# A change to a kernel

A Trainium2 kernel in raw Bass. Each change is traced through the code before it is run; then its result is given, and at the end why.

## The inputs

From the reference program:

~~~python
D_MODEL = 1024
BATCH = 1
SEQ = 512
DEPTH = 2
CTX_LEN = 256
GRID_W = 64
EPS = 1e-6
ROPE_BASE = 10000.0
D_FF = 4 * D_MODEL
GDN_HEADS = 4
GDN_DK = 128
GDN_DV = 128
GDN_CHUNK = 64
CONV_W = 5
MLA_HEADS = 4
MLA_Q_RANK = 256
MLA_KV_RANK = 128
MLA_NOPE = 64
MLA_ROPE = 32
MLA_DV = 64
Q_BLOCK = 128
HG_HEADS = 4
HG_DK = 128
HG_DV = 64
HG_CHUNK = 32
D_MIX = GDN_HEADS * GDN_DV + MLA_HEADS * MLA_DV + HG_HEADS * HG_DV
IN_SIZES = (GDN_HEADS * GDN_DK, GDN_HEADS * GDN_DK, GDN_HEADS * GDN_DV, GDN_HEADS * GDN_DV, 2 * GDN_HEADS, 2 * GDN_HEADS,
            MLA_Q_RANK, MLA_KV_RANK, MLA_ROPE,
            HG_HEADS * HG_DK, HG_HEADS * HG_DK, HG_HEADS * HG_DK, HG_HEADS * HG_DV, HG_HEADS * HG_DV)
D_IN = sum(IN_SIZES)
kernel_name = "hybrid_gdn_mla_hgrn2_dit_block"
F32 = jnp.float32
~~~

The reference program's inputs, by name, type and shape:

~~~text
x: float32 [1, 512, 1024]
c: float32 [1, 1024]
ctx: float32 [1, 256, 1024]
c_ctx: float32 [1024]
w_ada: float32 [2, 1024, 6144]
b_ada: float32 [2, 6144]
norm_mix_pre: float32 [2, 1024]
norm_mix_post: float32 [2, 1024]
norm_mlp_pre: float32 [2, 1024]
norm_mlp_post: float32 [2, 1024]
w_in: float32 [2, 1024, 4528]
w_out: float32 [2, 1024, 1024]
gdn_conv: float32 [2, 5, 1536]
gdn_a_log: float32 [2, 2, 4]
gdn_dt_bias: float32 [2, 2, 4]
gdn_norm: float32 [2, 128]
mla_q_norm: float32 [2, 256]
mla_kv_norm: float32 [2, 128]
mla_w_uq: float32 [2, 256, 384]
mla_w_ukv: float32 [2, 128, 512]
hgrn_lb_logits: float32 [2, 2, 512]
hgrn_norm: float32 [2, 64]
w_mlp1: float32 [2, 1024, 4096]
w_mlp2: float32 [2, 4096, 1024]
~~~

## The kernel

This version passes the check below. Parts that the changes do not touch are left out, as marked.

~~~python
import numpy as np
import concourse.bass as bass
from concourse import mybir
from contextlib import ExitStack
D, SEQ, CTX, DEPTH = 1024, 512, 256, 2
TOK = CTX + SEQ
KB = D // 128
FF = 4 * D
FB = FF // 128
CONV_W = 5
NC = TOK // 128
NCC = CTX // 128
# ... lines 13 to 33 left out
NSLOT = 3
# ... lines 35 to 37 left out
UNITS = ([("norm0", 0)] + [("qkv", i) for i in range(6)] + [("ba", 0), ("qkv", 6), ("qkv", 7), ("bat", 0), ("qkv", 8), ("qkv", 9), ("gcum", 0)]
         + [("l2", i) for i in range(4)] + [("qkv", 10)] + [("l2", i) for i in range(4, 8)] + [("qkv", 11)]
         + [("gate", i) for i in range(4)] + [("grms", i) for i in range(4)]
# ... lines 41 to 46 left out
SQUARES = ([("norm0", i) for i in range(8)] + [("l2", i) for i in range(8)] + [("grms", i) for i in range(4)]
# ... lines 48 to 50 left out
def number(table, layer, what, i=0):
    return layer * len(table) + table.index((what, i))
PROJ = ([("qkv", 0), ("qkv", 1), ("qkv", 2), ("ba", 0), ("qkv", 3), ("qkv", 4), ("qkv", 5)]
        + [("gate", 0), ("gate", 1), ("hq", 0), ("hq", 1)] + [("hf", i) for i in range(4)] + [("hi", 0), ("hgate", 0)]
        + [("ckv", 0), ("cq", 0)])
SUMS = ("norm0", "l2", "grms", "hrms", "cqsum", "ckvsum", "norm1", "norm2", "norm3")
ROOTS = [u for u in UNITS if u[0] in SUMS]
NOT_SUMS = [u for u in UNITS if u[0] not in SUMS]
def out_number(layer, what, i=0):
    return number(NOT_SUMS, layer, what, i) + 1
def trunk_program(nc, x, ctx, c, c_ctx, w_ada, b_ada, norm_mix_pre, norm_mix_post, norm_mlp_pre, norm_mlp_post,
# ... lines 62 to 67 left out
    with stack:
# ... lines 69 to 79 left out
        Y, Y_r = both("mixed", [128, KB, TOK])
        R, R_r = both("region", [128, 8, 4 * TOK])
        ring, ring_r = both("weights", [128, NSLOT, 2048])
# ... lines 83 to 90 left out
        S, S_r = both("state", [128, 4, 512])
# ... lines 92 to 106 left out
        def tokens(ap, lo=0):
            return ap[:, CTX + lo:CTX + TOK]
        def blocks(area):
            return R[:, area, :].rearrange("p (h t) -> p h t", t=TOK)
        def chunks(area):
            return R[:, area, :].rearrange("p (c h d) -> p c h d", c=NC, h=H)
        Yf = Y[:, :, :].rearrange("p a b -> p (a b)")
        Xf = X[:, :, :].rearrange("p a b -> p (a b)")
        def in_chunks(ap):
            return ap.rearrange("p (c h d) -> p c h d", c=NC, h=H)
        qT, kT, vT = blocks(0), blocks(1), blocks(5)
        vtok, ktok = chunks(6), chunks(5)
        NT, att = chunks(6), (chunks(7), chunks(3))
        decay0, decay1 = chunks(3), chunks(2)
        first_off = chunks(2)
        def heads(ap):
            return ap.rearrange("p (h d) -> p h d", h=H)
        INV = [in_chunks(Yf[:, 4 * TOK * d:4 * TOK * (d + 1)]) for d in range(2)]
        TT = [in_chunks(Xf[:, 4 * TOK * (1 - d):4 * TOK * (2 - d)]) for d in range(2)]
        def alternate(area, first, ci, s, h=None):
            tensor, part = area.tensor, area.ap[0]
            inner = [(2 * s, 64 // s), (4 * TOK + s, 2), (1, s)]
            offset = area.offset + first + 512 * ci
            if h is None:
                return bass.AP(tensor, offset, [part, (128, H)] + inner)
            return bass.AP(tensor, offset + 128 * h, [part] + inner)
        def inverse_alternate(ci, s, h=None):
            return alternate(Yf[:, :], 0, ci, s, h)
        def TT_alternate(ci, s, h=None):
            return alternate(Xf[:, :], 0, ci, s, h)
        def by_blocks(ap, s):
            return ap.rearrange("p (h n e r) -> p h n e r", h=H, e=2, r=s)
        SIZES = (2, 4, 8, 16, 32)
        def square_buffer(what, i, n):
            if what in ("norm0", "norm3"):
                return Y[:, i, :]
            if what in ("norm1", "norm2"):
# ... lines 144 to 150 stand in the diff
            if what == "l2":
                return Y[:, 4 + r % 4, :]
            if what == "grms":
                return blocks(2)[:, r % 4, :]
            n = r % root_buffers(what)
            return R[:, 7, TOK * n:TOK * (n + 1)]
        zpad = [Xf[:, 4 * TOK + i * 776:4 * TOK + i * 776 + 774] for i in range(2)]
        cacc = [R[:, 7, i * 776:i * 776 + 770] for i in range(2)]
        Sf = S[:, :, :].rearrange("p a b -> p (a b)")
        zlast, clast, decay_rows = Sf[:, 0:774], Sf[:, 776:1546], Sf[0:48, 1600:1728]
        gcum_held = R[:, 7, 1600:1792]
        Rb = R[:, :, :].rearrange("p a b -> p (a b)").rearrange("p (k t) -> p k t", t=TOK)
        Rb_r = R_r[:, :, :].rearrange("p a b -> p (a b)").rearrange("p (k t) -> p k t", t=TOK)
        hid_high, hid, hid_low = Rb_r[:, 0:8, :], Rb[:, 8:16, :], Rb_r[:, 8:16, :]
        w_high = [R_r[:, :, :].rearrange("p a b -> p (a b)")[:, 16 * TOK + 2048 * i:16 * TOK + 2048 * (i + 1)] for i in range(2)]
        q_high = [Rb_r[:, b, :] for b in (8, 9, 10, 11, 16, 17, 18, 19)]
        q_low = [Rb_r[:, b, :] for b in (24, 25, 26, 27)] + [Y_r[:, b, :] for b in range(4)]
        p_high = [X_r[:, (b + 4) % 8, :] for b in range(KB)]
        p_low = [Hm_r[:, b, :] for b in range(KB)]
        def proj_width(s):
            return 1024 if PROJ[s][0] in ("ba", "ckv") else 2048
        def proj_high(s):
            if s < 7:
                z = R_r[:, 3, 0:2048] if s % 2 else S_r[:, :, :].rearrange("p a b -> p (a b)")
            elif s < 17:
                z = S_r[:, :, :].rearrange("p a b -> p (a b)") if s % 2 else R_r[:, 7, 0:2048]
            else:
# ... lines 178 to 184 stand in the diff
        W = [chunks(4)[:, i] for i in range(NC)]
        kend = [piece(4), piece(5)]
        def lhs(ci, d):
            return chunks(3)[:, 2 * (ci % 3) + d]
        def new_values(d, n):
            return piece(2 * d + n % 2)
        def s_of(d, n):
            return chunks(4)[:, 3 * d + n % 3]
        beta, la, g_, gl, eg, egl, kd, neg, both_beta = (gd[:, i, :].rearrange("p (c d h) -> p c d h", c=NC, d=2) for i in range(9))
        pair_beta = ba[:, :, 0:4]
        def order(d):
            return list(range(NC)) if d == 0 else list(range(NCC))[::-1] + list(range(NCC, NC))[::-1]
        mask_in = sem("mask_in")
        ada_in = [sem(f"ada_in{i}") for i in range(2 * ADA_FIRST)]
        ada_out, ada_row, ada_tr, ada_read = sem("ada_out"), sem("ada_row"), sem("ada_transposed"), sem("ada_read")
        rows_clear = sem("rows_clear")
        rows1_in, vT1_ready = sem("rows1_in"), sem("vecT1_ready")
        const_in, rows_in, vec_in, rope_in = sem("const_in"), sem("rows_in"), sem("vec_in"), sem("rope_in")
        x_in = [sem(f"x_in{i}") for i in range(3)]
        w_in_s = [sem(f"w_loaded{i}") for i in range(NSLOT)]
        w_used = sem("w_used")
        gemm_out, gemm_evac = sem("gemm_out"), sem("gemm_evac")
        sq_ready, sq_used, rs_ready, rs_used = sem("sq_ready"), sem("sq_used"), sem("rs_ready"), sem("rs_used")
        xT_ready, xT_evac, vT_ready = sem("xT_ready"), sem("xT_evac"), sem("vecT_ready")
        consts_ready, vecs_ready, cs_ready, mods_ready = sem("consts_ready"), sem("vecs_ready"), sem("cs_ready"), sem("mods_ready")
        sel_ready = sem("sel_ready")
        x_ready, xn_ready, h_ready = sem("x_ready"), sem("xn_ready"), sem("h_ready")
        nr_ready, scaled = sem("normed_ready"), sem("mlp_scaled")
        pads_ready, conv_done, silu_done, l2_done = sem("pads_ready"), sem("conv_done"), sem("silu_done"), sem("l2_done")
        la_a, la_v, la_ready, gs_a, gs_v, gs_ready = (sem(n) for n in ("ba_exps", "ba_sums", "la_ready", "g_split", "g_diff", "g_ready"))
        lhs_ready, spans_out, spans_exp, p1_out, p1_done = (sem(n) for n in ("lhs_ready", "spans_out", "spans_exp", "p1_out", "p1_done"))
        rows_out, rows_copied, rows_kept, decays_in = (sem(n) for n in ("decay_rows_out", "decay_rows_copied", "decay_rows_kept", "decays_in"))
        pair_ready = sem("pair_ready")
        diag_a, diag_p, nt_ready, first_w, first_t, first_u = (
            sem(n) for n in ("diagonals_act", "diagonals_pool", "nt_ready", "first_w", "first_t", "first_u"))
        r1_out, w_ready, qt_out, qt_copied, q_out, u_ready = (
# ... lines 221 to 239 left out
        y_ready, cn_ready, rope_done, kr_copied = sem("y_ready"), sem("cn_ready"), sem("rope_done"), sem("kr_copied")
# ... lines 241 to 243 left out
        out_high_ready, out_low_ready, y_parts_early, y_parts_late = (
            sem(n) for n in ("out_high_ready", "out_low_ready", "y_parts_early", "y_parts_late"))
        w_high_ready, w_low_ready, h_low_ready, sum_ready = (
            sem(n) for n in ("w_high_ready", "w_low_ready", "h_low_ready", "sum_ready"))
        dve_step, act_step, pool_step = sem("dve_step"), sem("act_step"), sem("pool_step")
        block = stack.enter_context(nc.Block())
        def lo_of(l):
            return 0 if l < DEPTH - 1 else CTX
        def chunks_out(l):
            return [ci for ci in range(NC) if ci * 128 >= lo_of(l)]
# ... lines 254 to 286 left out
        def slot(l, what, i=0):
            return LOADS.index((l, what, i)) % NSLOT
# ... lines 289 to 302 left out
        QH, KH, VT = blocks(1), blocks(2), R[:, 3, 0:NC * 256].rearrange("p (c e) -> p c e", c=NC)
        KROT = R[:, 3, 3 * TOK:3 * TOK + SEQ]
        COS, SIN = R[:, 7, 2 * TOK:2 * TOK + SEQ], R[:, 7, 2 * TOK + SEQ:2 * TOK + 2 * SEQ]
        P_ = [R[:, 4, 0:TOK], R[:, 4, TOK:2 * TOK]]
        PT = [R[:, 4, 2 * TOK:3 * TOK], R[:, 4, 3 * TOK:4 * TOK], R[:, 0, 2 * TOK:3 * TOK], R[:, 0, 3 * TOK:4 * TOK]]
        HQ, HV, HGT = blocks(0), R[:, 1, 0:NC * 256].rearrange("p (c e) -> p c e", c=NC), R[:, 1, 2 * TOK:4 * TOK].rearrange("p (b t) -> p b t", b=2)
        HK, HF, QF = (blocks(2), blocks(4)), (blocks(3), blocks(5)), (blocks(6), blocks(0))
        HATT = chunks(7)
        PAIR_TOK = 256
        def decays(d, lv):
# ... lines 313 to 315 left out
            if lv == 1:
                at = Y[:, 4:6, :].rearrange("p a b -> p (a b)")
            else:
                end = 4 * TOK - 24 - n
                at = R[:, 3 if d == 0 else 5, end - n:end]
            return at.rearrange("p (h n) -> p h n", h=H)
# ... lines 322 to 328 left out
        ada_first = R[:, 1:7, :].rearrange("p a b -> p (a b)")[:, 0:2 * ADA_FIRST * 2048].rearrange("p (i n) -> p i n", n=2048)
        @block.sync
        def _(sp):
# ... lines 332 to 339 left out
            for l in range(DEPTH):
                for n, (_, what, i) in [(n, load) for n, load in enumerate(LOADS) if load[0] == l]:
# ... lines 342 to 352 left out
                    if (what, i) == ("ada", ADA_GDN_AT[l] + 7):
# ... lines 354 to 358 left out
                        for d, area in ((1, 2), (0, 3)):
                            sp.dma_start(R[:, area, :].rearrange("p (c n) -> p c n", c=NC),
# ... lines 361 to 384 left out
                    if what == "ba":
                        dst = ring[:, n % NSLOT, 0:KB * 128].rearrange("p (k n) -> p k n", k=KB)
# ... lines 387 to 391 left out
                    elif what == "uq":
                        dst = ring[:, n % NSLOT, 0:1024].rearrange("p (k h n) -> p k h n", k=2, h=H)
# ... lines 394 to 398 left out
                    else:
                        sp.dma_start(ring[:, n % NSLOT, 0:ks * wide].rearrange("p (k n) -> p k n", k=ks),
                                     src.rearrange("(k p) n -> p k n", p=128)).then_inc(w_in_s[n % NSLOT], 16)
            ot = R[:, 0:2, :].rearrange("p a b -> p (a b)")
# ... lines 403 to 406 left out
        rows = R[:, 0, 0:512].rearrange("p (a b) -> p a b", b=128)
        def load_rows(eng, l, arrived_sem):
            for t, at, src in ((0, V_BADA, b_ada[l]), (0, V_MIXPRE, norm_mix_pre[l]), (0, V_MIXPOST, norm_mix_post[l]),
# ... lines 410 to 412 left out
                eng.dma_start(rows[at:at + n, 2 * l + t, :], src.rearrange("(r f) -> r f", f=128)).then_inc(arrived_sem, 16)
# ... lines 414 to 420 left out
        def _(pool):
            count = [0]
            def link(ins):
                count[0] += 1
                ins.then_inc(pool_step, 1)
                pool.wait_ge(pool_step, count[0])
            pool.wait_ge(rows_clear, 1)
            load_rows(pool, 1, rows1_in)
            for l in range(DEPTH):
# ... lines 430 to 441 left out
                def weigh(ci):
                    for d in range(2):
                        last = times_columns(lhs(ci, d), strict[d], columns(la, ci, d))
                    last.then_inc(lhs_ready, 1)
                pool.wait_ge(la_ready, l + 1)
                pool.wait_ge(gemm_out, out_number(l, "qkv", 9))
                for ci in range(3):
                    weigh(ci)
                pool.wait_ge(l2_done, 8 * (l + 1))
                for ci in range(NC):
                    times_columns(INV[1][:, ci], ident, columns(beta, ci, 1)).then_inc(diag_p, 1)
                    if ci + 3 < NC:
                        pool.wait_ge(spans_out, base + ci + 1)
                        weigh(ci + 3)
                pool.wait_ge(decays_in, 32 * (l + 1))
                for ci in outs:
                    cc = slice(128 * ci, 128 * ci + 128)
                    pool.wait_ge(p1_out, base + ci + 1)
                    link(nc.gpsimd.tensor_tensor(decay1[:, ci], decay1[:, ci], qT[:, :, cc], ALU.mult))
                    nc.gpsimd.tensor_tensor(qT[:, :, cc], qT[:, :, cc], decay0[:, ci], ALU.mult).then_inc(qd_ready, 1)
                pool.wait_ge(qd_ready, outs_before(l + 1))
                pool.wait_ge(p1_done, base + NC)
                for ci in outs:
                    link(nc.gpsimd.tensor_tensor(att[1][:, ci], att[0][:, ci], tri[1].unsqueeze(1).to_broadcast([128, H, 128]), ALU.mult))
                    nc.gpsimd.tensor_tensor(att[0][:, ci], att[0][:, ci], tri[0].unsqueeze(1).to_broadcast([128, H, 128]), ALU.mult).then_inc(att_ready, 1)
                for n in range(NC):
                    for d in range(2 if n < NC - 1 else 0):
                        if n:
                            pool.wait_ge(u_out[d], (NC - 1) * l + n)
                        else:
                            pool.wait_ge(tok_evac, 2 * NC * l + NC + order(d)[0] + 1)
                            pool.wait_ge(c1_out, NC * (l + 1))
                        if n == 1:
                            pool.wait_ge(tok_evac, 2 * NC * (l + 1))
                        ci = order(d)[n]
                        nc.gpsimd.tensor_tensor(kend[d], ktok[:, ci], columns(kd, ci, d), ALU.mult).then_inc(kend_ready[d], 1)
# ... lines 478 to 498 stand in the diff
        @block.tensor
        def _(pe):
            mm, tr = nc.tensor.matmul, nc.tensor.transpose
            def arrived(l, what, i=0):
                n = LOADS.index((l, what, i))
                pe.wait_ge(w_in_s[n % NSLOT], landed(n))
                return ring[:, n % NSLOT, :]
            def free_pair(l, what, i=0):
                n = number(UNITS, l, what, i)
                if n >= 4:
                    pe.wait_ge(gemm_evac, n - 3)
                return pair(n)
            def streams(lo):
                return ([(0, CTX)] if lo == 0 else []) + [(CTX, TOK)]
            def project(dst, w, rhs, ks, m0, m, lo=0):
                for k in range(ks):
                    for a, b in streams(lo):
                        last = mm(dst[0:m, CTX + a:CTX + b], w[:, k, m0:m0 + m], rhs[:, k, a:b], start=(k == 0), stop=(k == ks - 1))
                return last
            def parts(l, what, i=0):
                s = PROJ.index((what, i))
                pe.wait_ge(proj_low_ready, len(PROJ) * l + s + 1)
                return (z.rearrange("p (k n) -> p k n", k=KB) for z in (proj_high(s), ring_r[:, slot(l, what, i), 0:proj_width(s)]))
            def products(dst, high, low, k, m, r_high, r_low, lo=0):
                for w, r in ((high, r_high), (low, r_high), (high, r_low)):
                    for a, b in streams(lo):
                        last = mm(dst[:, CTX + a:CTX + b], w[:, k, m], r[k][:, a:b],
                                  start=(k == 0 and w is high and r is r_high), stop=(k == KB - 1 and r is r_low))
                return last
            def gemm_parts(l, what, load, units, r_high, r_low, lo=0, r_ready=None):
                high, low = parts(l, what, load)
                dst = [free_pair(l, what, u) for u in units]
                if r_ready is None:
                    for j, u in enumerate(units):
                        for k in range(KB):
                            last = products(dst[j], high, low, k, slice(128 * (u % 2), 128 * (u % 2) + 128), r_high, r_low, lo)
# ... lines 535 to 598 left out
            def ada_finish(p, first):
                g = ADA_FIRST + p // 2
                ada_columns(g, ring[:, ada_load(p + 1) % NSLOT, :], 4 * (p - first))
            for l in range(DEPTH):
                lo = lo_of(l)
# ... lines 604 to 795 left out
                for u in range(4):
                    sum_squares(l, "grms", u, 1, ones, lo)
# ... lines 798 to 901 left out
                pe.wait_ge(rope_done, 5 * (l + 1))
# ... lines 903 to 906 left out
                    a = ATT0[l] + i
                    if i >= 2:
                        pe.wait_ge(pe_ready, a - 1)
                    dst = ps[:, 2 * (i % 2):2 * (i % 2) + 2, :].rearrange("p a b -> p (a b)")
                    for s0, s1 in ([(0, CTX)] if qt < NCC else [(0, CTX), (CTX, TOK)]):
                        last = mm(dst[:, CTX + s0:CTX + s1], QH[0:96, h, 128 * qt:128 * qt + 128], KH[0:96, h, s0:s1], start=True, stop=True)
                    last.then_inc(sc_out, 1)
                def output(p):
                    qt, h0 = steps[2 * p]
                    nk = NCC if qt < NCC else NC
                    pe.wait_ge(pt_ready, ATT0[l] + 2 * p + 2)
                    if p >= 2:
                        pe.wait_ge(pv_evac, ATT0[l] // 2 + p - 1)
                    for ck in range(nk):
                        for e in range(2):
                            h = h0 + e
                            last = mm(ps[64 * e:64 * e + 64, 6 + p % 2, 0:128], VT[:, ck, 64 * h:64 * h + 64],
                                      PT[(2 * p + e) % 4][:, 128 * ck:128 * ck + 128], start=(ck == 0), stop=(ck == nk - 1))
                    last.then_inc(pv_out, 1)
                scores(0)
                scores(1)
                for i, (qt, h) in enumerate(steps):
                    a, nk = ATT0[l] + i, (NCC if qt < NCC else NC)
                    if i + 2 < len(steps):
                        scores(i + 2)
                    pe.wait_ge(p_ready, a + 1)
                    if i >= 1:
                        pe.wait_ge(pt_ready, a)
                    dst = ps[:, 4:6, :].rearrange("p a b -> p (a b)")
                    for ck in range(nk):
                        last = tr(dst[:, CTX + 128 * ck:CTX + 128 * ck + 128], P_[i % 2][:, 128 * ck:128 * ck + 128], ident)
                    last.then_inc(pt_out, 1)
                    if i >= 2 and i % 2 == 0:
                        output(i // 2 - 1)
                output(len(steps) // 2 - 1)
                pe.wait_ge(pv_evac, ATT0[l + 1] // 2)
# ... lines 943 to 951 stand in the diff
                        m = slice(128 * (u % 2), 128 * (u % 2) + 128)
                        for k in (0, 1, 2, 3, 6, 7, 4, 5):
                            if u == 0 and k in (4, 5):
                                pe.wait_ge(y_parts_late, 2 * l + k - 3)
                            for w, part_of in ((high, "low"), (high, "high"), (low, "high")):
                                r = Y_r[:, k, :] if part_of == "low" else y_high[k]
                                for a, b in streams(lo):
                                    last = mm(dst[:, CTX + a:CTX + b], w[:, k, m], r[:, a:b],
                                              start=(k == 0 and part_of == "low"), stop=(k == 5 and w is low))
                        last.then_inc(gemm_out, 1)
                sum_added(l, "norm1", ones, lo)
                sum_squares(l, "norm2", 0, KB, ones, lo)
                for j in range(32):
                    what, i = mlp_load(j)
                    pe.wait_ge(w_low_ready, 32 * l + j + 1)
                    high = w_high[j % 2].rearrange("p (k n) -> p k n", k=KB)
                    low = ring_r[:, slot(l, what, i), :].rearrange("p (k n) -> p k n", k=KB)
                    if j == 0:
                        dst = [free_pair(l, what, u) for u in range(2)]
                        for k in range(KB):
                            pe.wait_ge(h_low_ready, 8 * l + k + 1)
                            for u in range(2):
                                for w, part, r in ((high, "low", Hm_r), (high, "high", Y_r), (low, "high", Y_r)):
                                    for a, b in streams(lo):
                                        last = mm(dst[u][:, CTX + a:CTX + b], w[:, k, 128 * u:128 * u + 128], r[:, k, a:b],
                                                  start=(k == 0 and part == "low"), stop=(k == KB - 1 and w is low))
                                if k == KB - 1:
                                    last.then_inc(gemm_out, 1)
                        continue
                    for u in (2 * i, 2 * i + 1):
                        dst = free_pair(l, what, u)
                        m = slice(128 * (u % 2), 128 * (u % 2) + 128)
                        for k in range(KB):
                            if what == "mlp2" and u % 8 == 0:
                                pe.wait_ge(hid_ready, FB * l + u + k + 1)
                            r_high, r_low = (Y_r[:, k, :], Hm_r[:, k, :]) if what == "mlp1" else (hid_high[:, k, :], hid_low[:, k, :])
# ... lines 988 to 1002 left out
        def _(act):
            af = nc.scalar.activation
            count = [0]
            def link(ins):
                count[0] += 1
                ins.then_inc(act_step, 1)
                act.wait_ge(act_step, count[0])
# ... lines 1010 to 1022 left out
            def roots_used(n):
# ... lines 1024 to 1031 left out
                if what in ("grms", "hrms"):
                    return y_ready, 6 * l + i + 1 + (4 if what == "hrms" else 0)
# ... lines 1034 to 1049 left out
            def proj_high_part(l, s):
# ... lines 1051 to 1054 left out
                af(proj_high(s), ring[:, n % NSLOT, 0:proj_width(s)], ACT.Copy).then_inc(proj_high_ready, 1)
            def out_high_part(l, i):
                n = LOADS.index((l, "out", i))
                act.wait_ge(w_in_s[n % NSLOT], landed(n))
                af(out_w_high[i], ring[:, n % NSLOT, :], ACT.Copy).then_inc(out_high_ready, 1)
            def high_part(l, j):
# ... lines 1061 to 1064 left out
                af(w_high[j % 2], ring[:, n % NSLOT, :], ACT.Copy).then_inc(w_high_ready, 1)
            def take_and_square(l, what, norm, lo):
                for b in range(KB):
# ... lines 1068 to 1072 left out
                    if what == "out" and b in (0, 3):
                        out_high_part(l, 2 if b == 0 else 3)
                    if b == KB - 2:
                        high_part(l, 0)
            def modulate(l, w, A, B):
                if w == 0:
                    act.wait_ge(mods_ready, l + 1)
                for b in range(KB):
                    act.wait_ge(xn_ready, 8 * (2 * l + w) + b + 1)
                    for a, e, s in segments(0 if w == 0 else lo_of(l)):
# ... lines 1083 to 1100 left out
            def ada_group(p):
                ada_rows(ADA_FIRST + p // 2, ring[:, ada_load(p + 1) % NSLOT, :], 6)
            act.wait_ge(xT_evac, 2 * NC)
            for l in range(DEPTH):
                lo = lo_of(l)
# ... lines 1106 to 1239 left out
                for u in range(4):
                    square(l, "grms", u, Y[:, u, lo:], lo)
                root_tables()
                inverse_roots(l, [("grms", u, 128, 1, lo) for u in range(4)])
                for u in range(4):
                    copied(l, "hq", u, af(HQ[:, u, lo:], tokens(finished(l, "hq", u), lo), ACT.Copy, scale=128 ** -0.5))
                    if u % 2 == 1:
                        proj_high_part(l, 11 + u // 2)
                for u in range(8):
                    copied(l, "hf", u, af(HF[u // 4][:, u % 4, :], tokens(finished(l, "hf", u)), ACT.Sigmoid, bias=zero_col))
                    if u % 2 == 1:
                        proj_high_part(l, 13 + u // 2)
                for ci in range(NC):
                    copied(l, "hi", ci, af(HV[:, ci, :], finished(l, "hi", ci)[:, 512:768], ACT.Copy))
                for u in range(2):
                    copied(l, "hgate", u, af(HGT[:, u, lo:], tokens(finished(l, "hgate", u), lo), ACT.Silu, bias=zero_col))
                for d in range(2):
                    for p in range(0, ADA_HGRN[l], 2):
                        ada_group(ADA_HGRN_AT[l] + ADA_HGRN[l] * d + p)
                    KE = chunks(3 if d == 0 else 5)
                    for ci in range(NC):
                        act.wait_ge(lv_out, lv_base(l, d) + level_items(l) + ci + 1)
                        af(KE[:, ci], ps[:, (level_items(l) + ci) % 6, :].rearrange("p (h d) -> p h d", h=H), ACT.Copy).then_inc(ke_evac, 1)
                proj_high_part(l, 17)
                proj_high_part(l, 18)
                act.wait_ge(ho_evac, o_count(l, 1, NC - 1))
                for u in range(2):
                    square(l, "hrms", u, Y[:, 6 + u, lo:], lo)
                root_tables()
                inverse_roots(l, [("hrms", u, 64, 1, lo) for u in range(2)])
                act.wait_ge(y_ready, 6 * l + 6)
                copied(l, "ckv", 0, af(CKV, tokens(finished(l, "ckv")), ACT.Copy))
                act.wait_ge(gemm_evac, number(UNITS, l, "ckv") + 1)
                square(l, "ckvsum", 0, CKV)
                copied(l, "cq", 0, af(CQ[:, 0, lo:], tokens(finished(l, "cq", 0), lo), ACT.Copy))
                inverse_roots(l, [("ckvsum", 0, 128, 1, 0)])
                act.wait_ge(gemm_evac, number(UNITS, l, "cq", 0) + 1)
                square(l, "cqsum", 0, CQ[:, 0, lo:], lo)
                copied(l, "cq", 1, af(CQ[:, 1, lo:], tokens(finished(l, "cq", 1), lo), ACT.Copy))
                act.wait_ge(gemm_evac, number(UNITS, l, "cq", 1) + 1)
                square(l, "cqsum", 1, CQ[:, 1, lo:], lo)
# ... lines 1281 to 1293 stand in the diff
                def probabilities(i):
                    a = ATT0[l] + i
                    act.wait_ge(mx_ready, a + 1)
                    if i >= 2:
                        act.wait_ge(pt_out, a - 1)
                    s = ps[:, 2 * (i % 2):2 * (i % 2) + 2, :].rearrange("p a b -> p (a b)")
                    af(P_[i % 2][:, 0:keys_of(i)], s[:, CTX:CTX + keys_of(i)], ACT.Exp, bias=sm[:, i % 2:i % 2 + 1], scale=96 ** -0.5,
                       accum_out=sm[:, 2 + i % 2:3 + i % 2]).then_inc(pe_ready, 1)
                def take_output(p):
                    qt, h0 = steps[2 * p]
                    act.wait_ge(pv_out, ATT0[l] // 2 + p + 1)
                    af(Y[:, 4 + h0 // 2, 128 * qt:128 * qt + 128], ps[:, 6 + p % 2, 0:128], ACT.Copy).then_inc(pv_evac, 1)
                probabilities(0)
                for i in range(len(steps)):
                    a = ATT0[l] + i
                    if i + 1 < len(steps):
                        probabilities(i + 1)
                    act.wait_ge(pt_out, a + 1)
                    if i >= 4:
                        act.wait_ge(pv_out, ATT0[l] // 2 + i // 2 - 1)
                    t = ps[:, 4:6, :].rearrange("p a b -> p (a b)")
                    af(PT[i % 4][:, 0:keys_of(i)], t[:, CTX:CTX + keys_of(i)], ACT.Copy).then_inc(pt_ready, 1)
                    if i >= 2 and i % 2 == 0:
                        take_output(i // 2 - 1)
                take_output(len(steps) // 2 - 1)
                act.wait_ge(pt_ready, ATT0[l + 1])
                act.wait_ge(pv_out, ATT0[l + 1] // 2)
                out_high_part(l, 1)
                take_and_square(l, "out", "norm1", lo)
                inverse_roots(l, [("norm1", 0, D, 2, lo)])
                high_part(l, 1)
                for b in range(KB):
                    x_done(act, 2 * l, b)
                    af(square_buffer("norm2", b, 0)[:, lo:], X[:, b, lo:], ACT.Square).then_inc(sq_ready, 1)
                inverse_roots(l, [("norm2", 0, D, KB, lo)])
                modulate(l, 1, A2, mods[:, l, 24:32, :])
                for j in range(32):
# ... lines 1331 to 1355 left out
        def _(dve):
            v = nc.vector
            count = [0]
            def link(ins):
                count[0] += 1
                ins.then_inc(dve_step, 1)
                dve.wait_ge(dve_step, count[0])
# ... lines 1363 to 1380 left out
            def low_part(l, j):
                at = slot(l, *mlp_load(j))
                dve.wait_ge(w_high_ready, 32 * l + j + 1)
                v.tensor_tensor(ring_r[:, at, :], ring[:, at, :], w_high[j % 2], ALU.subtract).then_inc(w_low_ready, 1)
            def proj_low_part(l, s):
                at = slot(l, *PROJ[s])
                dve.wait_ge(proj_high_ready, len(PROJ) * l + s + 1)
                w = proj_width(s)
                v.tensor_tensor(ring_r[:, at, 0:w], ring[:, at, 0:w], proj_high(s), ALU.subtract).then_inc(proj_low_ready, 1)
            def q_low_block(l, b):
                dve.wait_ge(q_high_ready, 8 * l + b + 1)
                v.tensor_tensor(q_low[b], Hm[:, b, :], q_high[b], ALU.subtract).then_inc(q_low_ready, 1)
            def p_low_block(l, b):
                dve.wait_ge(p_high_ready, 8 * l + b + 1)
                v.tensor_tensor(p_low[b], Hm[:, b, :], p_high[b], ALU.subtract).then_inc(p_low_ready, 1)
# ... lines 1396 to 1424 left out
            link(v.tensor_tensor(lbt[:, 0, :], l0, lbt[:, 2, :], ALU.subtract))
            v.tensor_tensor(lbt[:, 1, :], l1, lbt[:, 2, :], ALU.subtract).then_inc(lb_v, 1)
# ... lines 1427 to 1436 left out
            for l in range(DEPTH):
                lo = lo_of(l)
                def gain(dst, b0, at, plus_one):
                    g = vecs[:, 2 * l, at:at + 8].unsqueeze(2).to_broadcast([128, 8, 2])
# ... lines 1441 to 1511 left out
                v.tensor_tensor(gd[:, 6, :], gd[:, 3, :], gd[:, 2, :], ALU.subtract).then_inc(gs_v, 1)
# ... lines 1513 to 1538 left out
                def first_inverse(ci):
# ... lines 1540 to 1542 left out
                    at = inverse_alternate(ci, 1)
                    v.tensor_tensor(at, by_blocks(ps[:, 6 + ci % 2, :], 1), at, ALU.add).then_inc(first_u, 1)
                for ci in range(NC):
# ... lines 1546 to 1557 left out
                    at = TT_alternate(ci, 1)
                    last = v.tensor_tensor(at, first_off[:, ci].rearrange("p h (n e r) -> p h n e r", e=2, r=1), at, ALU.add)
# ... lines 1560 to 1562 left out
                for g, size in enumerate(SIZES):
# ... lines 1564 to 1569 left out
                    for ci in range(NC):
                        dve.wait_ge(qt_copied, lb0 + ci + 1)
                        at = TT_alternate(ci, size)
                        v.tensor_tensor(at, W[ci].rearrange("p h (n e r) -> p h n e r", e=2, r=size), at, ALU.add)
                    for ci in range(NC):
                        dve.wait_ge(q_out, lb0 + ci + 1)
                        at = inverse_alternate(ci, size)
                        v.tensor_tensor(at, by_blocks(ps[:, ci, :], size), at, ALU.add).then_inc(u_ready, 1)
# ... lines 1578 to 1593 left out
                def take_rows(d, n):
# ... lines 1595 to 1598 left out
                    O, y = heads(ps[:, 4 + d, :]), Y[:, 0:4, 128 * ci:128 * ci + 128]
# ... lines 1600 to 1636 left out
                def gated(what, u, y, gain, gate):
                    rs = roots(l, what, u)
                    link(v.tensor_tensor(y, y, rs[:, lo:], ALU.mult))
                    v.scalar_tensor_tensor(y, y, gain, gate, ALU.mult, ALU.mult).then_inc(y_ready, 1)
# ... lines 1641 to 1645 left out
                for u in range(4):
                    gated("grms", u, Y[:, u, lo:], vecs[:, 2 * l + 1, V_GN:V_GN + 1], GT[:, u, lo:])
# ... lines 1648 to 1672 left out
                for d in range(2):
# ... lines 1674 to 1681 left out
                    for lv in range(NLEV):
# ... lines 1683 to 1687 left out
                        for j, p in enumerate(pairs):
# ... lines 1689 to 1694 left out
                            at = HATT[:, 2 * p:2 * p + 2].rearrange("p c h d -> p (c h) d").rearrange("p r (n e s) -> p r n e s", e=2, s=s)
                            mask = masks[:, lv + (7 if d == 0 else 0), :].rearrange("p (n e s) -> p n e s", e=2, s=s)[:, :, 1 - d, :]
                            o = ps[:, (diagonals + i) % 6, :].rearrange("p (r n s) -> p r n s", r=2 * H, s=s)
                            v.copy_predicated(at[:, :, :, 1 - d, :], mask.unsqueeze(1).to_broadcast([128, 2 * H, n, s]), o).then_inc(lv_evac, 1)
                    for n, ci in enumerate(order(d)):
# ... lines 1700 to 1706 left out
                                v.tensor_copy(S[:, 0, 0:256], U).then_inc(hs_ready, 1)
                            else:
                                dve.wait_ge(hs_ready, k)
                                if n >= 2 and o_count(l, d, n - 1) > o_count(l, d, -1):
                                    dve.wait_ge(ho_out, o_count(l, d, n - 1))
                                for h in range(H):
                                    e = slice(64 * h, 64 * h + 64)
                                    last = v.scalar_tensor_tensor(S[:, n % 2, e], S[:, (n - 1) % 2, e], ebl[:, h, ci:ci + 1], U[:, e], ALU.mult, ALU.add)
                                last.then_inc(hs_ready, 1)
                        if ci in chunks_out(l):
                            dve.wait_ge(ho_out, o_count(l, d, n))
                            O = ps[:, 2 + n % 2, 0:256].rearrange("p (b t) -> p b t", b=2)
                            y = Y[:, 6:8, 128 * ci:128 * ci + 128]
                            if d == 0:
                                v.tensor_copy(y, O).then_inc(ho_evac, 1)
                            else:
                                v.tensor_tensor(y, y, O, ALU.add).then_inc(ho_evac, 1)
                dve.wait_ge(ada_tr, ADA_FIRST + ADA_HGRN_AT[l] // 2 + ADA_HGRN[l])
                add_bias(l, 40, 48, ps[:, 7, 0:16])
                if l == 0:
                    add_bias(1, 0, 16, ps[:, 7, 16:48])
                v.tensor_copy(cst[:, 5:6], mods[:, l, 47, 0:1]).then_inc(ada_read, 1)
                link(gain(G2, 40, V_MLPPOST, False))
                for u in range(2):
                    gated("hrms", u, Y[:, 6 + u, lo:], vecs[:, 2 * l + 1, V_HN:V_HN + 1], HGT[:, u, lo:])
                rs = roots(l, "ckvsum")
                v.scalar_tensor_tensor(CKV, CKV, vecs[:, 2 * l + 1, V_KVN:V_KVN + 1], rs, ALU.mult, ALU.mult).then_inc(cn_ready, 1)
                rs = roots(l, "cqsum")
                for u in range(2):
                    v.scalar_tensor_tensor(CQ[:, u, lo:], CQ[:, u, lo:], vecs[:, 2 * l + 1, V_QN + u:V_QN + u + 1], rs[:, lo:],
                                           ALU.mult, ALU.mult).then_inc(cn_ready, 1)
                dve.wait_ge(rope_in, 32 * (l + 1))
                cos, sin = COS[64:96], SIN[96:128]
                def rotate(dst, src, swapped, turned):
                    link(v.tensor_tensor(turned, swapped, sin, ALU.mult))
                    link(v.tensor_tensor(dst, src, cos, ALU.mult))
# ... lines 1743 to 1748 stand in the diff
                    rotate(q, q, ROT[96:128, h, 0:SEQ], ROT[64:96, h, 0:SEQ])
                steps = att_steps(l)
                def maximum(i):
                    a = ATT0[l] + i
                    nk = CTX if steps[i][0] < NCC else TOK
                    dve.wait_ge(sc_out, a + 1)
                    s = ps[:, 2 * (i % 2):2 * (i % 2) + 2, :].rearrange("p a b -> p (a b)")
                    link(v.reduce_max(sm[:, 4 + i % 2:5 + i % 2], s[:, CTX:CTX + nk], axis=AX.X))
                    v.tensor_scalar(sm[:, i % 2:i % 2 + 1], sm[:, 4 + i % 2:5 + i % 2], -(96 ** -0.5), None, ALU.mult).then_inc(mx_ready, 1)
                maximum(0)
                for i in range(len(steps)):
                    a = ATT0[l] + i
                    nk = CTX if steps[i][0] < NCC else TOK
                    if i + 1 < len(steps):
                        maximum(i + 1)
                    dve.wait_ge(pe_ready, a + 1)
                    link(v.reciprocal(sm[:, 6 + i % 2:7 + i % 2], sm[:, 2 + i % 2:3 + i % 2]))
                    p = P_[i % 2][:, 0:nk]
                    v.tensor_scalar(p, p, sm[:, 6 + i % 2:7 + i % 2], None, ALU.mult).then_inc(p_ready, 1)
                dve.wait_ge(pv_evac, ATT0[l + 1] // 2)
                for b in (4, 5):
# ... lines 1770 to 1778 stand in the diff
                add_normed(l, "norm1", lo)
                dve.wait_ge(x_ready, KB * (2 * l + 1))
                rs = roots(l, "norm2")
                for b in range(KB + 2):
                    if b < KB:
                        v.tensor_tensor(Hm[:, b, lo:], X[:, b, lo:], rs[:, lo:], ALU.mult).then_inc(xn_ready, 1)
                    if b >= 2:
                        dve.wait_ge(h_high_ready, 8 * l + b - 1)
                        v.tensor_tensor(Hm_r[:, b - 2, lo:], Hm[:, b - 2, lo:], Y_r[:, b - 2, lo:], ALU.subtract).then_inc(h_low_ready, 1)
                low_part(l, 1)
                for j in range(32):
                    what, i = mlp_load(j)
                    for u in (2 * i, 2 * i + 1):
                        b = u % 8
                        if what == "mlp2" and u < 8:
                            continue
                        dve.wait_ge(gemm_evac, number(UNITS, l, what, u) + 1)
                        if what == "mlp1":
                            z = hid[:, b, lo:]
                            v.tensor_tensor(hid_high[:, b, lo:], z, z, ALU.mult)
                            link(v.tensor_tensor(z, z, z, ALU.mult))
                            v.tensor_tensor(hid_low[:, b, lo:], z, hid_high[:, b, lo:], ALU.subtract).then_inc(hid_ready, 1)
                        else:
                            if u >= 16:
                                dve.wait_ge(sum_ready, 24 * l + u - 15)
                            dst = (Hm if u >= 24 else total)[:, b, lo:]
                            v.tensor_tensor(dst, total[:, b, lo:], partial[:, b % 2, lo:], ALU.add).then_inc(sum_ready, 1)
                            if 25 <= u < 31:
                                add_square(l, "norm3", b, lo)
                    if j + 2 < 32:
                        low_part(l, j + 2)
                add_normed(l, "norm3", lo)
                dve.wait_ge(x_ready, KB * (2 * l + 2))
            ot = R[:, 0:2, :].rearrange("p a b -> p (a b)")
            for i in range(2 * SEQ // 128):
                dve.wait_ge(out_tr, i + 1)
# ... lines 1815 to 1843 left out
~~~

## The check

Each version is built for the chip and then run in the instruction-level simulator with its race detector on. The run must end, and the outputs must be finite and agree with the reference within bounds. A version can fail by a data race, a semaphore race, a deadlock, NaN or inf, wrong values, a read of memory that it has not written, or a refusal by the build. The simulator fills memory that was never written with NaN and refuses most reads of bytes that still belong to an earlier tile.

## Change 1, to the kernel above

~~~diff
--- before.py
+++ after.py
@@ -144,7 +144,7 @@
                 return blocks((2 if what == "norm1" else 0) + i // 4)[:, i % 4, :]
             if what == "l2":
                 return X[:, i % 4, :]
-            return R[:, 4 if what == "grms" else 6, TOK * (n % 4):TOK * (n % 4 + 1)]
+            return R[:, 4, TOK * (n % 4):TOK * (n % 4 + 1)]
         def root_buffers(what):
             return 4 if what in ("l2", "grms") else 2
         def root_buffer(what, r):
@@ -178,7 +178,7 @@
                 z = R_r[:, s - 15, 0:2048]
             return z[:, 0:proj_width(s)]
         y_high = [Rb_r[:, b, :] for b in (24, 25, 26, 27, 0, 1, 22, 23)]
-        out_w_high = [R_r[:, 7, 0:2048], w_high[1], w_high[0], w_high[1]]
+        out_w_high = [S_r[:, :, :].rearrange("p a b -> p (a b)"), w_high[1], w_high[0], w_high[1]]
         partial, total = Rb[:, 22:24, :], Rb[:, 24:32, :]
         def piece(i):
             return Yf[:, 4 * TOK + 512 * i:4 * TOK + 512 * (i + 1)].rearrange("p (h d) -> p h d", h=H)
@@ -478,21 +478,23 @@
                 pool.wait_ge(ho_evac, o_count(l, 1, NC - 1))
                 pool.dma_start(R[64:96, 7, 2 * TOK:2 * TOK + SEQ], k_rope[:, 0:SEQ]).then_inc(rope_in, 16)
                 pool.dma_start(R[96:128, 7, 2 * TOK + SEQ:2 * TOK + 2 * SEQ], k_rope[:, SEQ:2 * SEQ]).then_inc(rope_in, 16)
+                lo = lo_of(l)
+                def y_parts(b):
+                    link(nc.gpsimd.tensor_copy(y_high[b][:, lo:], Y[:, b, lo:]))
+                    nc.gpsimd.tensor_tensor(Y_r[:, b, lo:], Y[:, b, lo:], y_high[b][:, lo:], ALU.subtract).then_inc(y_parts_early, 1)
+                pool.wait_ge(y_ready, 6 * l + 4)
+                for b in range(4):
+                    y_parts(b)
+                pool.wait_ge(y_parts_early, 6 * l + 4)
                 pool.wait_ge(rope_done, 5 * l + 1)
                 for h in range(H):
                     ins = nc.gpsimd.tensor_copy(KH[64:96, h, :], KR[64:96, :])
                 ins.then_inc(kr_copied, 1)
-                lo = lo_of(l)
                 pool.wait_ge(kr_copied, l + 1)
                 pool.wait_ge(rope_done, 5 * (l + 1))
                 pool.wait_ge(y_ready, 6 * (l + 1))
-                for b in (0, 1, 2, 3, 6, 7):
-                    link(nc.gpsimd.tensor_copy(y_high[b][:, lo:], Y[:, b, lo:]))
-                    nc.gpsimd.tensor_tensor(Y_r[:, b, lo:], Y[:, b, lo:], y_high[b][:, lo:], ALU.subtract).then_inc(y_parts_early, 1)
-                    if b == 0:
-                        pool.wait_ge(out_high_ready, 4 * l + 1)
-                        at = slot(l, "out", 0)
-                        nc.gpsimd.tensor_tensor(ring_r[:, at, :], ring[:, at, :], out_w_high[0], ALU.subtract).then_inc(y_parts_early, 1)
+                for b in (6, 7):
+                    y_parts(b)
                 for b in range(KB):
                     pool.wait_ge(h_ready, 16 * l + 8 + b + 1)
                     nc.gpsimd.tensor_copy(Y_r[:, b, lo:], Hm[:, b, lo:]).then_inc(h_high_ready, 1)
@@ -943,9 +945,8 @@
                 pe.wait_ge(y_ready, 6 * (l + 1))
                 for i in range(4):
                     if i == 0:
-                        pe.wait_ge(y_parts_early, 7 * (l + 1))
-                    else:
-                        pe.wait_ge(out_low_ready, 3 * l + i)
+                        pe.wait_ge(y_parts_early, 6 * (l + 1))
+                    pe.wait_ge(out_low_ready, 4 * l + i + 1)
                     high, low = (z.rearrange("p (k n) -> p k n", k=KB) for z in (out_w_high[i], ring_r[:, slot(l, "out", i), :]))
                     for u in (2 * i, 2 * i + 1):
                         dst = free_pair(l, "out", u)
@@ -1281,13 +1282,12 @@
                 inverse_roots(l, [("cqsum", 0, 256, 2, lo)])
                 for h in range(H):
                     copied(l, "uk", h, af(KH[0:64, h, :], tokens(finished(l, "uk", h))[0:64], ACT.Copy))
+                out_high_part(l, 0)
                 for h in range(H):
                     af(ROT[96:128, h, 0:SEQ], finished(l, "uq", h)[96:128, 512:1024], ACT.Copy)
                     copied(l, "uq", h, af(QH[0:96, h, lo:], tokens(pair(number(UNITS, l, "uq", h)), lo)[0:96], ACT.Copy))
                 for ci in range(NC):
                     copied(l, "vt", ci, af(VT[:, ci, :], finished(l, "vt", ci)[:, 512:768], ACT.Copy))
-                act.wait_ge(rope_done, 5 * (l + 1))
-                out_high_part(l, 0)
                 steps = att_steps(l)
                 def keys_of(i):
                     return CTX if steps[i][0] < NCC else TOK
@@ -1743,6 +1743,11 @@
                     v.tensor_tensor(dst, dst, turned, ALU.add).then_inc(rope_done, 1)
                 v.tensor_copy(KR[64:96, 0:CTX], rows_held[64:96, 0:CTX])
                 rotate(KR[64:96, CTX:TOK], rows_held[64:96, CTX:TOK], rows_held[96:128, CTX:TOK], KROT[64:96])
+                def out_low_part(i):
+                    at = slot(l, "out", i)
+                    dve.wait_ge(out_high_ready, 4 * l + i + 1)
+                    v.tensor_tensor(ring_r[:, at, :], ring[:, at, :], out_w_high[i], ALU.subtract).then_inc(out_low_ready, 1)
+                out_low_part(0)
                 for h in range(H):
                     dve.wait_ge(gemm_evac, number(UNITS, l, "uq", h) + 1)
                     q = QH[64:96, h, CTX:TOK]
@@ -1770,9 +1775,7 @@
                     link(v.tensor_copy(y_high[b][:, lo:], Y[:, b, lo:]))
                     v.tensor_tensor(Y_r[:, b, lo:], Y[:, b, lo:], y_high[b][:, lo:], ALU.subtract).then_inc(y_parts_late, 1)
                 for i in (1, 2, 3):
-                    at = slot(l, "out", i)
-                    dve.wait_ge(out_high_ready, 4 * l + i + 1)
-                    v.tensor_tensor(ring_r[:, at, :], ring[:, at, :], out_w_high[i], ALU.subtract).then_inc(out_low_ready, 1)
+                    out_low_part(i)
                 for b in range(1, KB - 1):
                     add_square(l, "norm1", b, lo)
                 low_part(l, 0)
~~~

### Trace

1. Hunks in order.
 - `square_buffer`: the fallback (hrms, cqsum, ckvsum) moves from R area 6 to area 4; grms stays in 4.
 - `out_w_high[0]`: from `R_r[:, 7, 0:2048]` to all of `S_r` (4*512 = 2048 columns).
 - Pool: the splits of Y blocks 0..3 move ahead of the `rope_done` waits, behind `y_ready >= 6l+4`. Blocks 6, 7 stay late. The low part of out 0 leaves Pool.
 - PE: `y_parts_early` goes from 7(l+1) to 6(l+1), and `out_low_ready` from 3l+i to 4l+i+1 for every i.
 - ACT: `out_high_part(l, 0)` moves from after vt to between uk and uq, without its `rope_done` wait.
 - DVE: `out_low_part(0)` is added after the K rotation, and the loop for 1, 2, 3 uses the same function.

2. Area 4 as a square buffer. Areas hold 4*768 = 3072 columns and TOK*(n%4+1) is at most 3072, so the access is in bounds. Could area 4 still be live? `HK` holds `blocks(4)` for d=1. ACT waits `ho_evac, o_count(l, 1, NC - 1)` before the hrms squares. The last d=1 outputs come from PE after its use of HK[1], and DVE evacuates them before that count is reached. The old hf and W contents are older still.

3. Who takes area 4 next? `P_`, `PT[0]` and `PT[1]` lie in area 4 and are written by ACT, starting with `probabilities(0)`. ACT's own `inverse_roots(... "cqsum" ...)` comes before that and needs PE's sums of those squares. The scores also need QH, which derives from cq. So the squares have been read before P_ is written. The homes of CKV, CQ, ROT and KR are in left-out lines. Whether one of them is in area 4 cannot be read here.

4. Why the squares had to move: `y_high[0..3]` is Rb blocks 24..27, and 24*768 = 18432 = 6*3072, so exactly area 6. These are now written while ACT does ckvsum and cqsum. With the squares in area 4, the two no longer meet. The other printed area 6 users are `QF[0] = blocks(6)`, `q_low` (qkv phase) and `total` (MLP). Pool passes `ho_evac` for d=1 before the splits, so QF[0] is finished. `total` is later than attention. The old squares with n%4 over five consecutive uses would cover all four blocks of area 6. That fits no MLA operand living there during the norms; ROT, written later, is not settled by this. The retained `rope_done, 5 * (l + 1)` before blocks 6 and 7 (Rb 22, 23, in area 5) suits an occupant of area 5.

5. Early split of Y[:, 0..3]. The final write is `gated("grms", ...)`, which increments `y_ready` once per u. Per layer there are 4 + 2 increments, so layer 0 reaches 4 after grms and layer 1 reaches 10; Pool waits 4 and 10. The increments come from DVE in one fixed order, so 6l+4 cannot be met by hrms ones. Does anyone read the unsplit Y 0..3 later? ACT's grms squares precede gated. hrms uses Y 6:8, attention output goes to Y[:, 4 + h0 // 2], and PE reads Y_r only after its waits. No printed reader remains.

6. Pool order inside `y_parts`: `link` waits for the copy before the subtract reads y_high. Columns `lo:` are 0: in layer 0 and 256: in layer 1, matching `streams(lo)` on PE. The operands are SBUF only, which GpSimd needs.

7. `y_parts_early` count. Layer 0: four early, `wait_ge(…, 4)`, then two, total 6. Layer 1: 10, then 12. PE waits 6 and 12. The seventh increment of the old count belonged to the removed out 0 subtract. A left-out wait on this semaphore is not visible.

8. `out_low_ready`: DVE increments for 0, 1, 2, 3, giving 1..4 and 5..8. PE waits 4l+i+1, i.e. 1, 2, 3, 4 and 5, 6, 7, 8. Each value means the part of that i. `out_high_ready` is still raised by ACT in order 0, 1, 2, 3, and DVE waits 4l+i+1. Both agree.

9. S as the high weights of out 0. The latest earlier S users are odd `proj_high` for s = 7..15, then the HGRN states `S[:, n % 2, e]` written by DVE and read by PE. ACT has passed the final `ho_evac`, raised by DVE after `ho_out`; DVE's queue is strict FIFO, so its state writes and reads are earlier. PE's S reads end before the last `ho_out`. That gives the order without the dropped `rope_done` wait. That wait guarded COS at R[:, 7, 1536:2048], which the old buffer overlapped; S does not overlap it. The low part and the matmul read S afterwards.

10. Next writer of S: `proj_high(0)` of layer 1. PE's out units 0 and 1 read S, and ACT takes every out unit in `take_and_square` before MLP. So the next layer's writes come after. `rows_held`, kept from the projections until rope, is a question: can it be in S? The odd proj_high steps fill all 2048 columns of S in between, so it cannot. KR is written only now and its location is left out; Pool copies it without ACT waiting `kr_copied`, so KR in S would be a race. No printed line says so.

11. Does the earlier `out_high_part` deadlock? ACT waits for load ("out", 0) to land. Its ring slot is that of the load three before. PE's vt follows uq, and uq's pairs need ACT's evacuations. If out 0 replaced the vt weight, ACT would block on itself. LOADS is left out. With cq, the K/V weight(s), uq, out 0, the third predecessor is cq or, with separate weights, the uk one; both are consumed before ACT finishes the uk copies. The placement just after uk fits either.

12. DVE at `out_low_part(0)` waits on ACT, whose preceding work (ckv, cq copies, roots, uk copies) needs DVE for `y_ready` and `cn_ready`, already issued. Pool's `rope_done, 5l+1` is raised by the K rotation before this. ACT's uq and vt copies need no uq rotation. PE's scores later wait 5(l+1), reached once DVE resumes. No cycle.

13. The in-place subtract writes ring_r. DVE gets the load's arrival through ACT's wait and `out_high_ready`. ACT's read of the ring is complete at that increment. PE waits `out_low_ready`. The engine changed from Pool to DVE, but the operands are all SBUF at partition 0.

14. Weighing. The counters close, the moved square buffer and S close on `ho_evac`, and the early y_high closes on the square move. The riskiest new access is ACT's write of out 0's high part into S while rope is unfinished; `act.wait_ge(ho_evac, o_count(l, 1, NC - 1))` closes it. The left-out addresses of ROT, KR and CKV and the LOADS order keep some risk of a race or a hang. The forecast is a pass.

Verdict before the run: it passes the check (chance of passing: 82 in 100).

### Result

The version passed the check. It also gave the right result on a Trainium2 chip.

## Why change 1 passed

A near version failed with a data race:

~~~text
RaceCondition: Serialization hazard (Pool instruction with Q7 core 4 reading SBUF partitions 64-79 then Pool instruction with Q7 core 0 reading SBUF partitions 64-79): the earlier instruction is Pool instruction #91 and engine Pool is only synchronized with Pool instructions through #90 when the current instruction issues; two Q7 cores both reading, or both writing, the same 16 SBUF partitions at the same time can corrupt data and hang the Pool engine (seen on trn2 hardware). Make the Pool engine wait for the earlier instruction's completion before it issues the current one.
Earlier instruction:
[cut]
~~~

From that version to this one:

~~~diff
--- before.py
+++ after.py
@@ -486,4 +486,5 @@
                 for b in range(4):
                     y_parts(b)
+                pool.wait_ge(y_parts_early, 6 * l + 4)
                 pool.wait_ge(rope_done, 5 * l + 1)
                 for h in range(H):
~~~

The change moves four full-height splits on Pool directly in front of four copies that start at partition 64. The last of the splits is the subtract in `y_parts(3)`. It reads `Y[:, 3, lo:]` from partition 0, so Q7 core 4 serves partitions 64-79. Next comes `nc.gpsimd.tensor_copy(KH[64:96, h, :], KR[64:96, :])`. Its operand starts at 64, so core 0 serves those same partitions.

`link` waits only for the copy inside `y_parts`; the subtract increments `y_parts_early` instead. `pool.wait_ge(y_parts_early, 6 * l + 4)` waits for that increment: 4 in layer 0, 10 in layer 1. The `rope_done` wait after it concerns DVE's K rotation and does not cover the subtract.

The near version lacked this one wait. Its message says Pool is synchronized only through #90 when #91 is the earlier instruction. That fits the linked copy as #90 and the subtract as #91; the later text is cut, so this pairing is likely.

The deciding rule, two cores on the same 16 partitions even when both only read, comes from the message. The Trainium skill's GPSIMD page says only that consecutive Pool instructions are no barrier between cores, with stale reads as its case. On the way back to start 0, `pool.wait_ge(kr_copied, l + 1)` precedes blocks 6 and 7. The old order put all splits after that wait.

The trace in hindsight. The forecast was right. No single step decided it: the counters in steps 7 and 8, the square buffer in step 4 and S in step 9 carried it, and all recount correctly. Asides in steps 4 and 2 are false without changing the outcome. Step 4's list of the other printed users of area 6 leaves out `vtok` and `NT`, both `chunks(6)`, and `ada_first`, which spans areas 1 to 6. Step 2 speaks of old hf contents in area 4, but `HF` is `blocks(3)` and `blocks(5)`. The real hazard was missed, too. Step 7 treats `wait_ge(…, 4)` only as a count, and neither it nor step 6 compares the start partitions of neighbouring Pool instructions, 0 and then 64. Step 14 accordingly names ACT's write into S as the riskiest access.

Steps 3, 4, 10 and 11 rested on left-out addresses of ROT, KR and CKV and on the LOADS order. The simulator pass settles those doubts for the simulator: no race and no hang there. The right result on the chip agrees, without proving every schedule.

To carry over. When Pool instructions are reordered so that operands starting at different partitions become neighbours, map each to its Q7 cores from its start partition and check for a wait on the last earlier instruction's completion, even when both only read the shared partitions.
